# A change to a kernel

A Trainium2 kernel in raw Bass. Each change is traced through the code before it is run; then its result is given, and at the end why.

## The inputs

From the reference program:

~~~python
D_MODEL = 2048
BATCH = 1
SEQ = 256
DEPTH = 2
DEC_BATCH = 8
DEC_SEQ = 8
PAST_LEN = 2048
PAGE_SIZE = 128
N_META = 16
N_EVEN = (DEPTH + 1) // 2
N_ODD = DEPTH // 2
D_A = D_MODEL // 2
H_A = 8
BS_A = D_A // H_A
CONV_A = 4
C_RG = 8.0
D_B = D_MODEL // 2
H_B = 8
DK_B = D_B // H_B
DV_B = D_B // H_B
CHUNK_B = 64
LB_FLOOR = 1e-30
D_C = D_MODEL // 2
GROUP_C = 16
G_C = D_C // GROUP_C
P_C = 64
D_FF = ((8 * D_MODEL // 3 + 127) // 128) * 128
CONV_F = 3
EPS = 1e-6
EVEN_SPLITS = (D_A, D_A, D_B, D_B, D_B, D_B)
EVEN_SPLIT_IDX = tuple(int(v) for v in np.cumsum(EVEN_SPLITS)[:-1])
kernel_name = "hybrid_rglru_hgrn2_s5_convffn_step"
F32 = jnp.float32
~~~

The reference program's inputs, by name, type and shape:

~~~text
x_prompt: float32 [1, 256, 2048]
x_sample: float32 [8, 8, 2048]
state_a_conv: float32 [1, 8, 3, 1024]
state_a_h: float32 [1, 8, 1024]
state_b_S: float32 [1, 8, 8, 128, 128]
state_c_re: float32 [1, 8, 64, 64]
state_c_im: float32 [1, 8, 64, 64]
state_ffn_conv: float32 [2, 8, 2, 5504]
meta_tokens: float32 [16, 2048]
g_mix: float32 [2, 2048]
w_in_e: float32 [1, 2048, 6144]
conv_a_w: float32 [1, 4, 1024]
conv_a_b: float32 [1, 1024]
w_ra: float32 [1, 8, 128, 128]
b_ra: float32 [1, 8, 128]
w_ia: float32 [1, 8, 128, 128]
b_ia: float32 [1, 8, 128]
lam_a: float32 [1, 1024]
lb_logits: float32 [1, 1024]
gn_b: float32 [1, 1024]
w_out_e: float32 [1, 2048, 2048]
w_in_c: float32 [1, 2048, 1024]
lam_re: float32 [1, 64, 64]
lam_im: float32 [1, 64, 64]
log_dt: float32 [1, 64]
bmat_re: float32 [1, 64, 64, 16]
bmat_im: float32 [1, 64, 64, 16]
cmat_re: float32 [1, 64, 16, 64]
cmat_im: float32 [1, 64, 16, 64]
d_skip: float32 [1, 1024]
w_glu_v: float32 [1, 1024, 2048]
w_glu_g: float32 [1, 1024, 2048]
g_ffn: float32 [2, 2048]
w_up: float32 [2, 2048, 5504]
w_gate: float32 [2, 2048, 5504]
conv_f_w: float32 [2, 3, 5504]
conv_f_b: float32 [2, 5504]
w_down: float32 [2, 5504, 2048]
g_final: float32 [2048]
~~~

## The kernel

This version passes the check below. Parts that the changes do not touch are left out, as marked.

~~~python
import numpy as np
import concourse.bass as bass
from concourse import mybir
from contextlib import ExitStack
F32 = mybir.dt.float32
F32R = mybir.dt.float32r
ALU = mybir.AluOpType
ACT = mybir.ActivationFunctionType
ds = bass.ds
P = 128
D = 2048
DC = D // P
META, SEQ = 16, 256
TP = META + SEQ
NS, LS = 8, 8
T = TP + NS * LS
DA = D // 2
HEADS = DA // P
FFC = 43
DFF = FFC * P
EPS = 1e-6
C_RG = 8.0
RING = 4
TILE_K = 8
TW = TILE_K * P
PARTS = [(0, 15), (15, 14), (29, 14)]
# ... lines 27 to 33 stand in the diff
UNITS = PCH + NS
POOL_HEAD, DVE_HEAD, ROW_TURNS = 16, 33, 6
BANDS = {7: (0, 1, 2), 8: (3, 4, 5), 9: (6, 7, 8), 10: (9, 10, 11), 11: (12, 13, 14, 15)}
CREDIT = 4
BANK_CREDIT = 3
# ... lines 39 to 47 left out
class Steps:
    def __init__(self, eng, sem):
        self.eng, self.sem, self.base, self.k, self.i, self.per = eng, sem, 0, 0, None, 0
    def then(self, ins):
        ins.then_inc(self.sem, 1)
        self.k += 1
        if self.i is None:
# ... lines 55 to 60 stand in the diff
    def leave(self, end):
        assert self.k == self.per, (self.k, self.per)
        self.base += end * self.per
        self.k, self.i = 0, None
class Phase:
    def __init__(self, name, bodies, tiles, groups, banks, tile0, group0):
        self.name, self.bodies, self.tiles, self.groups, self.banks = name, bodies, tiles, groups, banks
        self.tile0, self.group0 = tile0, group0
    def tile(self, i, j):
        return i * self.tiles + (self.tile0 + j)
# ... lines 71 to 74 left out
    def bank(self, r):
        return r % self.banks
# ... lines 77 to 89 left out
def conv_row_parts(total, own):
    out = []
    for q in range(-(-total // P)):
# ... lines 93 to 95 left out
        if b > own:
            lo = max(a, own)
            out.append((q, lo - a, b - lo, "s", lo - own))
    return out
STORES_A = len(conv_row_parts(216, 24)) + 2
STORES_F = len(conv_row_parts(774, 86))
STORES_C = 4
def build(nc, a, o):
    PH, _ = plan()
    ctx = ExitStack()
    with ctx:
        def sb(name, shape, dt=F32):
            return ctx.enter_context(nc.sbuf_tensor(name, shape, dt))
        def sem(name):
            return ctx.enter_context(nc.semaphore(name))
# ... lines 111 to 118 left out
        rs = sb("rs", [P, T])
# ... lines 120 to 123 left out
        tiny = sb("tiny", [P, 12, HEADS])
# ... lines 125 to 127 left out
        def place(name, shape, at, dt=F32):
# ... lines 129 to 134 left out
        def union(at, *items):
            out = []
            for name, shape in items:
                t, at = place(name, shape, at)
# ... lines 139 to 154 left out
        xs, _ = place("xs", [P, 2, PAIRS, T], 0)
        U5, CTm, BTm, A5, st5, ys5, tmp5, car5, A16 = union(
            at_u, ("U5", [P, 8, T]), ("CTm", [P, 8, 2, P]), ("BTm", [P, 8, 2, P]), ("A5", [P, 2, 2, PAIRS]),
            ("st5", [P, NS, 2, PAIRS]), ("ys5", [P, 2, T]), ("tmp5", [P, 2, 2 * PAIRS * (TP // CH)]), ("car5", [P, 2, PAIRS, TP // CH - 1]), ("A16", [P, 2, 2, PAIRS]))
        fin5, = union(at_u + 4 * (8 * T + 32 * P + 4 * PAIRS + NS * 2 * PAIRS + 2 * T), ("fin5", [P, 1 + NS, 2, PAIRS]))
        io5o, = union(at_u + 4 * (8 * T + 16 * P), ("io5o", [2 * PAIRS, 9, P]))
        r5, CN, CX, Bn, BX, B2, io5, zz = union(
            0, ("r5", [PAIRS, 16, P]), ("CN", [P, 2, 8, P5]), ("CX", [P, 2, 8, P]), ("Bn", [P, 2, PAIRS, C5]),
            ("BX", [P, 2, 8, P]), ("B2", [P, 2, PAIRS, C5]), ("io5", [2 * PAIRS, NS, P]), ("zz", [P, 4, PAIRS]))
        GS, VT = union(at_u, ("GS", [P, T]), ("VT", [P, T]))
        yg, yo = union(at_u, ("yg", [P, 2, T]), ("yo", [P, 3, D]))
        bank = [ctx.enter_context(nc.psum_tensor(f"bank{i}", [P, 512], F32)) for i in range(8)]
# ... lines 167 to 172 stand in the diff
        split = sem("split")
        used = sem("used")
        evac = sem("evac")
        h_hi, h_lo = sem("h_hi"), sem("h_lo")
        act_hi, act_lo = sem("act_hi"), sem("act_lo")
        ssq_added = sem("ssq_added")
        ms_done = sem("ms_done")
        ms_inv = sem("ms_inv")
        rstd = sem("rstd")
        dchain, pchain = sem("dchain"), sem("pchain")
        consts_in, rows_in, x_in = sem("consts_in"), sem("rows_in"), sem("x_in")
        rows_t, rows_c = sem("rows_t"), sem("rows_c")
        x_t, x_c = sem("x_t"), sem("x_c")
        once = sem("once")
        lam_v, lam_a = sem("lam_v"), sem("lam_a")
        out_dma = sem("out_dma")
        sg, sk, bandin, sfx, km = sem("sg"), sem("sk"), sem("bandin"), sem("sfx"), sem("km")
        p_ready, a_ready, a_used = sem("p_ready"), sem("a_ready"), sem("a_used")
        conv_in, ct, xc, gates, gates_read = sem("conv_in"), sem("ct"), sem("xc"), sem("gates"), sem("gates_read")
        aa, th, t_in, mu, b_ready, ga, oa = sem("aa"), sem("th"), sem("t_in"), sem("mu"), sem("b_ready"), sem("ga"), sem("oa")
        kt, tk_copied = sem("kt"), sem("tk_copied")
        row_turn = sem("row_turn")
        u_ready, s_done, inter = sem("u_ready"), sem("s_done"), sem("inter")
        sbg, oo, oms, oinv, osq, ob = sem("sbg"), sem("oo"), sem("oms"), sem("oinv"), sem("osq"), sem("ob")
        wr_in, ss_in, s_out = sem("wr_in"), sem("ss_in"), sem("s_out")
        up_in, cv0, cv2, gelu, prod = sem("up_in"), sem("cv0"), sem("cv2"), sem("gelu"), sem("prod")
        sf_in, sf_t, sf_c = sem("sf_in"), sem("sf_t"), sem("sf_c")
        nc_t, nc_c, nc_v = sem("nc_t"), sem("nc_c"), sem("nc_v")
        in5, a5v, a5a, t5, c5, x5, x5a = (sem(n) for n in ("in5", "a5v", "a5a", "t5", "c5", "x5", "x5a"))
        scan5, scan5p, a16, fs_t, fs_c, y5, y5v, y5g = (sem(n) for n in ("scan5", "scan5p", "a16", "fs_t", "fs_c", "y5", "y5v", "y5g"))
        gsig = sem("gsig")
        yg_done, y_t, y_c = sem("yg_done"), sem("y_t"), sem("y_c")
        block = ctx.enter_context(nc.Block())
        def one(t, c):
            return t[:, ds(c, 1), :].rearrange("p a t -> p (a t)")
        def part(t, c, r):
            return t[:, ds(c, 1), r, :].rearrange("p a t -> p (a t)")
        def col(name, k=0):
            return prm[:, COL[name] + k:COL[name] + k + 1]
        def dcol(name, i, k=0):
            return prm[:, ds(i + (COL[name] + k), 1)]
        def padded(t, start, pitch):
            return t[:, start:start + NS * pitch].rearrange("p (s w) -> p s w", w=pitch)
        def samples(t):
            return t[:, TP:T].rearrange("p (s w) -> p s w", w=LS)
        def bands(t, d):
            return t[:, 0:T].rearrange("p (c w) -> p c w", w=CH)[:, :, d:CH]
# ... lines 220 to 266 stand in the diff
            rowsets = [
                [(a["g_mix"].rearrange("l (c p) -> (l c) p", p=P), 32), (a["g_ffn"].rearrange("l (c p) -> (l c) p", p=P), 32),
                 (flat(a["g_final"]), 16)],
                *[[(a["conv_f_w"].rearrange("l k (c p) -> (l k c) p", p=P)[86 * q:86 * q + 86], 86)] for q in range(3)],
                [(a["conv_f_b"].rearrange("l (c p) -> (l c) p", p=P), 86)],
                [(a["conv_a_w"][0].rearrange("k (c p) -> (k c) p", p=P), 32), (flat(a["conv_a_b"][0]), 8),
                 (a["b_ra"][0], 8), (a["b_ia"][0], 8), (flat(a["lam_a"][0]), 8), (flat(a["lb_logits"][0]), 8),
                 (flat(a["gn_b"][0]), 8), (flat(a["d_skip"][0]), 8)],
# ... lines 275 to 279 left out
            xp, xsm = a["x_prompt"][0], a["x_sample"].rearrange("s t d -> (s t) d")
# ... lines 281 to 289 left out
            def load(ph, i, j, w, k0, kn, c):
                e.wait_ge(split, ph.tile(i, j) + 1)
                e.dma_start(raw[:, j % RING, 0:kn * P].rearrange("p (k n) -> p k n", k=kn),
                            w[k0 * P:(k0 + kn) * P, ds(c, P)].rearrange("(k p) n -> p k n", p=P)) \
                    .then_inc(landed[j % RING], 16)
# ... lines 295 to 302 left out
            def ffn(l):
                for p, (f0, n) in enumerate(PARTS):
# ... lines 305 to 307 left out
                    with e.Fori(0, 8) as i:
                        for j in range(4):
                            k0, kn = halves(n)[j % 2]
# ... lines 311 to 320 left out
        def _(e):
            sc = nc.scalar
            def round_tile(ph, i, j):
                e.wait_ge(landed[j % RING], (ph.slot_use(i, j) + 1) * 16)
                e.wait_ge(used, ph.tile(i, j) + 1 + RING)
                sc.activation(wh[:, j % RING, :], raw[:, j % RING, :], ACT.Copy).then_inc(rounded, 1)
            def hi_of_x(ph, i, r, g, c):
                e.wait_ge(evac, ph.group(i, r) + 1 + BANK_CREDIT)
                sc.activation(part(h, c, 0), one(X, c), ACT.Copy, scale=prm[:, ds(c + g, 1)]).then_inc(h_hi, 1)
            def norm_root(n):
                e.wait_ge(ms_inv, n + 1)
                sc.activation(rs[:], rs[:], ACT.Sqrt).then_inc(rstd, 1)
# ... lines 333 to 385 left out
            def end_of(i, j):
# ... lines 387 to 393 left out
                if j == 5:
                    e.wait_ge(s_done, n * (UNITS + 1))
                    e.dma_start(o["p_b_S"][0, 0, ds(i, 1)].rearrange("a k v -> k (a v)"), SR[:, PCH % 8, :]).then_inc(s_out, 16)
                    e.dma_start(o["s_b_S"][0, :, ds(i, 1)].rearrange("s a k v -> k s (a v)"), SS[:]).then_inc(s_out, 16)
                    e.wait_ge(oinv, n)
                    sc.activation(SB[:], SB[:], ACT.Sqrt).then_inc(osq, 1)
                if j == 6:
                    e.wait_ge(ob, n)
                    sc.activation(part(act, i * 2 + 1, 0), OB[:], ACT.Copy).then_inc(act_hi, 1)
# ... lines 403 to 413 left out
            def store_rows(src, parts, dst_p, dst_s):
                for q, r0, n, whose, to in parts:
                    dst = dst_p if whose == "p" else dst_s
                    e.dma_start(dst[to:to + n], src[r0:r0 + n, q, :]).then_inc(out_dma, 16)
            for q in range(3):
                w = (P, 216 - P, 72)[q]
                e.wait_ge(nc_t, q + 1)
                sc.activation(orow[0:w, q, :], BM[q % 2][0:w, 0:P], ACT.Copy).then_inc(nc_c, 1)
# ... lines 422 to 424 left out
            e.dma_start(o["p_a_h"][0].rearrange("s (c p) -> (s c) p", p=P), orow[0:8, 2, :]).then_inc(out_dma, 16)
            e.dma_start(o["s_a_h"][0].rearrange("s (c p) -> (s c) p", p=P), orow[8:72, 2, :]).then_inc(out_dma, 16)
            def ffn(l, gnext):
                for q in range(6):
                    w = min(P, 688 - q * P)
                    e.wait_ge(sf_t, l * 6 + q + 1)
                    sc.activation(SF.rearrange("p a f -> p (a f)")[:, q * P:q * P + w], BM[q % 2][:, 0:w], ACT.Copy).then_inc(sf_c, 1)
                norm_root(NORMS[f"up{l}0"])
                for p, (f0, n) in enumerate(PARTS):
                    ph = PH[f"up{l}{p}"]
                    cc = l * FFC + f0
                    with e.Fori(0, n) as i:
                        for j in range(4):
                            round_tile(ph, i, j)
                            if j == 1:
                                e.wait_ge(up_in, i + (cc + 1))
                                sc.activation(CV[:, 0:UPW - 2], UP[:, 2:UPW], ACT.Identity,
                                              scale=dcol("conv_f_w", i, (l * 3 + 2) * FFC + f0),
                                              bias=dcol("conv_f_b", i, l * FFC + f0)).then_inc(cv0, 1)
                            if j == 2:
                                e.wait_ge(cv2, i + (cc + 1))
                                sc.activation(CV[:, 0:UPW - 2], CV[:, 0:UPW - 2], ACT.Gelu_apprx_tanh).then_inc(gelu, 1)
                            if j == 3:
                                e.wait_ge(prod, i + (cc + 1))
                                sc.activation(part(act, i, 0), AC[:], ACT.Copy).then_inc(act_hi, 1)
                    ph = PH[f"down{l}{p}"]
                    last = p == len(PARTS) - 1
                    with e.Fori(0, ph.bodies - (last and l == 1)) as i:
                        for j in range(4):
                            round_tile(ph, i, j)
                            if last and gnext is not None and j % 2:
                                hi_of_x(ph, i, j // 2, gnext, i * 2 + j // 2)
                e.wait_ge(out_dma, 16 * (STORES_A if l == 0 else STORES_A + STORES_F + STORES_C))
                for q in range(7):
                    w = min(P, 774 - q * P)
                    e.wait_ge(nc_t, 3 + l * 7 + q + 1)
                    sc.activation(orow[0:w, q, :], BM[q % 2][0:w, 0:P], ACT.Copy).then_inc(nc_c, 1)
                e.wait_ge(nc_c, 3 + l * 7 + 7)
                store_rows(orow, conv_row_parts(774, 86), o["p_f_conv"][l].rearrange("s r (c p) -> (s r c) p", p=P),
# ... lines 464 to 469 stand in the diff
            sc.activation(r5[:, 6, :], r5[:, 5, :], ACT.Exp).then_inc(a5a, 1)
# ... lines 471 to 489 stand in the diff
            e.wait_ge(fs_c, 9)
            for r, (np_, ns_) in enumerate((("p_c_re", "s_c_re"), ("p_c_im", "s_c_im"))):
                e.dma_start(o[np_][0, 0].rearrange("(q g) p -> q (g p)", g=2), io5o[32 * r:32 * r + 32, 0, :]).then_inc(out_dma, 16)
                e.dma_start(o[ns_][0].rearrange("s (q g) p -> q s (g p)", g=2), io5o[32 * r:32 * r + 32, 1:9, :]).then_inc(out_dma, 16)
            ph = PH["glu"]
            with e.Fori(0, ph.bodies) as i:
                for j in range(4):
                    round_tile(ph, i, j)
                    if j % 2:
                        e.wait_ge(used, ph.tile(i, j) + 1 + CREDIT)
                        sc.activation(GS[:], bank[j][:, 0:T], ACT.Sigmoid).then_inc(gsig, 1)
# ... lines 501 to 503 left out
            e.wait_ge(out_dma, 16 * (STORES_A + 2 * STORES_F + STORES_C))
            for c in range(DC):
                e.wait_ge(y_t, c + 1)
                sc.activation(yo[:, 0:2, c * P:(c + 1) * P], bank[c % 2][:, 0:256].rearrange("p (a n) -> p a n", a=2), ACT.Copy)
                sc.activation(yo[0:64, 2, c * P:(c + 1) * P], bank[c % 2][0:64, 256:384], ACT.Copy).then_inc(y_c, 1)
                if c % 4 == 3:
                    c0, c1 = (c - 3) * P, (c + 1) * P
                    e.wait_ge(y_c, c + 1)
                    e.dma_start(o["y_prompt"][0, 0:P, c0:c1], yo[:, 0, c0:c1]).then_inc(out_dma, 16)
                    e.dma_start(o["y_prompt"][0, P:2 * P, c0:c1], yo[:, 1, c0:c1]).then_inc(out_dma, 16)
                    e.dma_start(o["y_sample"].rearrange("s t d -> (s t) d")[:, c0:c1], yo[0:64, 2, c0:c1]).then_inc(out_dma, 16)
            e.wait_ge(out_dma, 16 * (STORES_A + 2 * STORES_F + STORES_C + 12))
            e.wait_ge(s_out, 32 * HEADS + 16)
        @block.gpsimd
        def _(e):
            gp = nc.gpsimd
            st = Steps(e, pchain)
            def square(xc, first):
                if first:
                    gp.tensor_tensor(ssq[:], xc, xc, ALU.mult).then_inc(ssq_added, 1)
                else:
                    st.then(gp.tensor_tensor(sq[:], xc, xc, ALU.mult))
                    gp.tensor_tensor(ssq[:], ssq[:], sq[:], ALU.add).then_inc(ssq_added, 1)
# ... lines 527 to 532 left out
            with e.Fori(0, HEADS) as i:
                n = i + 1
                e.dma_start(WR[:, 0, :], a["w_ra"][0, ds(i, 1)].rearrange("a k n -> k (a n)")).then_inc(wr_in, 16)
                e.dma_start(WR[:, 1, :], a["w_ia"][0, ds(i, 1)].rearrange("a k n -> k (a n)")).then_inc(wr_in, 16)
                st.enter(i, POOL_HEAD)
                e.wait_ge(bandin, n)
                for d in range(CH):
# ... lines 540 to 547 left out
                    e.wait_ge(a_ready, i * CH + (d + 1))
                    gp.tensor_tensor(PB[:, d % 2, 0:NCH * w].rearrange("p (c w) -> p c w", w=w), bands(Q, d),
                                     bands(K, 0) if d == 0 else bands(GG[:, d % 2, :], d), ALU.mult).then_inc(p_ready, 1)
                    if d == 10:
                        e.dma_start(SS[:], a["state_b_S"][0, :, ds(i, 1)].rearrange("s a k v -> k s (a v)")).then_inc(ss_in, 16)
                    if d == 1:
# ... lines 554 to 557 left out
                        for m in range(4):
                            nb = 3 if m < 2 else 2
                            for b in range(nb):
                                c0 = 32 * b + 8 * m
                                ins = gp.tensor_tensor(KM3[:, m, c0:c0 + 8], K[:, 256 + c0:264 + c0], FZ[:, 256 + c0:264 + c0], ALU.mult)
                        ins.then_inc(km, 1)
# ... lines 564 to 566 left out
                gp.tensor_tensor(IG[:, 1:T], IG[:, 1:T], RT[:, 1:T], ALU.mult).then_inc(b_ready, 1)
                st.leave(HEADS)
            def squares(ph, groups, norm):
                e.wait_ge(ms_done, norm)
                st.then(gp.memset(ssq[:], 0.0))
                with e.Fori(0, ph.bodies) as i:
                    st.enter(i, 2)
                    for r in range(2):
                        e.wait_ge(evac, ph.group(i, groups[r]) + 1 + BANK_CREDIT)
# ... lines 576 to 583 left out
            e.wait_ge(act_lo, 2 * HEADS)
# ... lines 585 to 588 left out
            e.wait_ge(evac, PH["win"].group(0, 0) + BANK_CREDIT)
# ... lines 590 to 592 left out
            for r, n in enumerate(("bmat_re", "bmat_im")):
                e.dma_start(Bn[:, r], a[n][0].rearrange("(q g) p c -> (g p) q c", g=2)).then_inc(in5, 16)
            for r, n in enumerate(("cmat_re", "cmat_im")):
                e.dma_start(CN[:, r], a[n][0].rearrange("(j g) c p -> (g c) j p", g=8)).then_inc(in5, 16)
            for r, n in enumerate(("state_c_re", "state_c_im")):
                e.dma_start(io5[32 * r:32 * r + 32], a[n][0].rearrange("s (q g) p -> q s (g p)", g=2)).then_inc(in5, 16)
# ... lines 599 to 605 stand in the diff
            load_past(1)
            squares(PH["glu"], (1, 3), 3)
            squares(PH["down12"], (0, 1), 4)
        @block.vector
        def _(e):
            v = nc.vector
            st = Steps(e, dchain)
            def split_tile(ph, i, j):
                e.wait_ge(rounded, ph.tile(i, j) + 1 + RING)
                v.tensor_tensor(wl[:, j % RING, :], raw[:, j % RING, :], wh[:, j % RING, :].bitcast(F32), ALU.subtract) \
                    .then_inc(split, 1)
            def multiplied(ph, i, j):
                e.wait_ge(used, ph.tile(i, j) + 1 + CREDIT)
            def lo_of_x(c, g, hn):
                e.wait_ge(h_hi, hn)
                hi = part(h, c, 0).bitcast(F32)
                v.scalar_tensor_tensor(out=part(h, c, 1), in0=one(X, c), scalar=prm[:, ds(c + g, 1)], in1=hi,
                                       op0=ALU.mult, op1=ALU.subtract).then_inc(h_lo, 1)
            def norm_inverse(n):
                e.wait_ge(ms_done, n + 1)
                st.then(v.tensor_scalar(rs[:], BO[:, 0:T], 1.0 / D, EPS, ALU.mult, ALU.add))
                v.reciprocal(rs[:], rs[:]).then_inc(ms_inv, 1)
                e.wait_ge(rstd, n + 1)
            v.memset(tiny[:, 11, 0:1], 0.0).then_inc(split, CREDIT)
            v.memset(tiny[:, 11, 1:2], 0.0).then_inc(used, CREDIT)
            v.memset(tiny[:, 11, 2:3], 0.0).then_inc(evac, BANK_CREDIT)
            v.memset(tiny[:, 11, 3:4], 0.0).then_inc(a_ready, 2)
            v.memset(tiny[:, 11, 4:5], 0.0).then_inc(a_used, 2)
            v.memset(tiny[:, 11, 5:6], 0.0).then_inc(s_out, 16)
            v.memset(ones[:], 1.0)
            for c in range(DC):
                e.wait_ge(x_t, c + 1)
                v.tensor_copy(X[:, c, :], bank[c % 2][:, 0:T]).then_inc(x_c, 1)
# ... lines 639 to 648 left out
            for c in range(DC):
                e.wait_ge(h_hi, c + 1)
                v.scalar_tensor_tensor(out=h[:, c, 1, :], in0=X[:, c, :], scalar=col("g_mix", c), in1=h[:, c, 0, :].bitcast(F32),
                                       op0=ALU.mult, op1=ALU.subtract).then_inc(h_lo, 1)
# ... lines 653 to 656 left out
            v.tensor_tensor(tiny[:, 5, :], lb, lb, ALU.subtract).then_inc(lam_v, 1)
# ... lines 658 to 822 left out
            def add_to_x(ph, i, r, j, g, norm):
                c = i * 2 + r
                multiplied(ph, i, j)
                v.tensor_tensor(one(X, c), one(X, c), bank[ph.bank(r)][:, 0:T], ALU.add).then_inc(evac, 1)
# ... lines 827 to 834 left out
            def ffn(l, gnext, norm_next):
# ... lines 836 to 841 left out
                for p, (f0, n) in enumerate(PARTS):
# ... lines 843 to 846 left out
                    with e.Fori(0, n) as i:
                        st.enter(i, 1)
                        for j in range(4):
                            split_tile(ph, i, j)
                            if j == 1:
# ... lines 852 to 854 left out
                                v.tensor_tensor(UPs[:, :, 2:2 + LS], samples(pv), samples(rs), ALU.mult).then_inc(evac, 1)
# ... lines 856 to 863 left out
                                v.scalar_tensor_tensor(out=CV[:, 0:UPW - 2], in0=UP[:, 0:UPW - 2], scalar=w(i, 0),
                                                       in1=CV[:, 0:UPW - 2], op0=ALU.mult, op1=ALU.add).then_inc(cv2, 1)
                            if j == 3:
                                multiplied(ph, i, 3)
                                v.tensor_tensor(GT[:], bank[1][:, 0:T], rs[:], ALU.mult).then_inc(evac, 1)
                                e.wait_ge(evac, ph.group(i, 1) + 1 + BANK_CREDIT)
                                e.wait_ge(gelu, i + (cc + 1))
                                v.tensor_tensor(AC[:, 0:TP], GT[:, 0:TP], CV[:, 0:TP], ALU.mult)
                                v.tensor_tensor(samples(AC), samples(GT), CVs[:, :, 0:LS], ALU.mult).then_inc(prod, 1)
                                e.wait_ge(prod, i + (cc + 1))
                                e.wait_ge(act_hi, i + (slots + 1))
                                v.tensor_tensor(part(act, i, 1), AC[:], part(act, i, 0).bitcast(F32), ALU.subtract).then_inc(act_lo, 1)
                        st.leave(n)
                    ph = PH[f"down{l}{p}"]
                    last = p == len(PARTS) - 1
                    g = gnext if last else None
                    end = last and l == 1
                    with e.Fori(0, ph.bodies - end) as i:
                        for j in range(4):
                            split_tile(ph, i, j)
                            if j % 2:
                                add_to_x(ph, i, j // 2, j, g, norm_next)
                    if end:
                        for r in range(2):
                            add_to_x(ph, ph.bodies - 1, r, 2 * r + 1, None, norm_next)
# ... lines 889 to 894 stand in the diff
            v.tensor_copy(r5[:, 14, 0:1], r5[:, 2, 0:1]).then_inc(a5v, 1)
            e.wait_ge(a5a, 1)
            for g in range(2):
                sl = slice(g * P5, (g + 1) * P5)
                v.tensor_scalar(r5[:, 5, sl], r5[:, 0, sl], r5[:, 3, g:g + 1], None, ALU.mult)
                ins = v.tensor_scalar(r5[:, 7, sl], r5[:, 1, sl], r5[:, 3, g:g + 1], None, ALU.mult)
            ins.then_inc(a5v, 1)
# ... lines 902 to 924 left out
            st.then(v.tensor_tensor(R(8), R(8), R(9), ALU.add))
            st.then(v.tensor_tensor(R(8), R(8), R(14), ALU.mult))
            st.then(v.tensor_tensor(R(9), R(13), R(0), ALU.mult))
            st.then(v.scalar_tensor_tensor(out=R(10), in0=R(12), scalar=-1.0, in1=R(1), op0=ALU.add, op1=ALU.mult))
            st.then(v.tensor_tensor(R(9), R(9), R(10), ALU.subtract))
            v.tensor_tensor(R(9), R(9), R(14), ALU.mult).then_inc(a5v, 1)
            for r in range(2):
                for g in range(2):
# ... lines 933 to 941 stand in the diff
                        multiplied(ph, i, j)
                        v.tensor_tensor(one(U5, i * 2 + j // 2), bank[ph.bank(j // 2)][:, 0:T], rs[:], ALU.mult).then_inc(evac, 1)
            e.wait_ge(t5, 1)
            az = BM[0][:, 0:4 * PAIRS].rearrange("p (k n) -> p k n", k=4)
            v.tensor_copy(A5[:, 0, 0, :], az[:, 0, :])
            v.tensor_copy(A5[:, 0, 1, :], az[:, 0, :])
            v.tensor_scalar(A5[:, 1, 0, :], az[:, 1, :], -1.0, None, ALU.mult)
            v.tensor_copy(A5[:, 1, 1, :], az[:, 1, :])
# ... lines 950 to 961 left out
            v.tensor_scalar(A16[:, 1, 0, :], im, -1.0, None, ALU.mult).then_inc(a16, 1)
# ... lines 963 to 970 left out
            for r in range(2):
                for g in range(2):
                    rowsl = slice(g * P5, (g + 1) * P5)
                    ins = v.tensor_copy(BX[rowsl, r].rearrange("p j (q g c) -> p (j q) g c", q=4, g=2)[:, :, g, :], B2[rowsl, r])
            ins.then_inc(a5v, 1)
            for b in range(8):
                dst = (CTm if b < 4 else BTm)[:, b % 2 * 4:b % 2 * 4 + 4, b % 4 // 2, :]
                e.wait_ge(t5, b + 2)
                v.tensor_copy(dst, BM[(b + 1) % 2][:].rearrange("p (j n) -> p j n", j=4)).then_inc(c5, 1)
            e.wait_ge(t5, 10)
# ... lines 981 to 998 stand in the diff
                for j in range(4):
                    split_tile(ph, i, j)
                    if j % 2:
                        c = i * 2 + j // 2
                        e.wait_ge(gsig, i * 2 + (j // 2 + 1))
                        st.then(v.tensor_tensor(VT[:], bank[j - 1][:, 0:T], GS[:], ALU.mult))
                        v.tensor_tensor(one(X, c), one(X, c), VT[:], ALU.add).then_inc(evac, 2)
                        lo_of_x(c, COL["g_ffn"] + DC, i * 2 + (3 * DC + j // 2 + 1))
                st.leave(ph.bodies)
            ffn(1, None, 4)
            norm_inverse(NORMS["final"])
            for c in range(DC):
                if c >= 2:
                    e.wait_ge(y_t, c - 1)
                v.scalar_tensor_tensor(out=yg[:, c % 2, :], in0=X[:, c, :], scalar=col("g_final", c), in1=rs[:],
                                       op0=ALU.mult, op1=ALU.mult).then_inc(yg_done, 1)
# ... lines 1015 to 1025 stand in the diff
                    ins = pe.matmul(out, wlo, hi, start=False, stop=last and k == kn - 1)
                    if halfway is not None and k == kn // 2 - 1:
                        halfway()
                ins.then_inc(used, 1)
            def free(ph, i, r):
                e.wait_ge(evac, ph.group(i, r) + (1 + BANK_CREDIT - ph.banks))
            def from_h(k0):
                return lambda k: (h[:, k0 + k, 0, :], h[:, k0 + k, 1, :])
            def from_act(k0):
                return lambda k: (act[:, k0 + k, 0, :], act[:, k0 + k, 1, :])
# ... lines 1036 to 1046 left out
            for c in range(DC):
                if c >= 2:
                    e.wait_ge(x_c, c - 1)
                for t in range(3):
                    n = (P, P, T - 2 * P)[t]
                    ins = pe.transpose(bank[c % 2][:, t * P:t * P + n], xin[0:n, t, c * P:(c + 1) * P], ident[0:n, 0:n])
                ins.then_inc(x_t, 1)
# ... lines 1054 to 1057 left out
            def band(i, d):
                w = CH - d
                e.wait_ge(p_ready, i * CH + (d + 1))
                e.wait_ge(a_used, i * CH + (d + 1))
                pe.matmul(BA[d % 2][:, 0:NCH * w], ones[:], PB[:, d % 2, 0:NCH * w], start=True, stop=True).then_inc(a_ready, 1)
            def updates(i, b):
# ... lines 1064 to 1068 left out
                for u in range(4 * b, min(4 * b + 4, UNITS)):
# ... lines 1070 to 1077 left out
                    if row not in (None, r0):
                        ins.then_inc(row_turn, 1)
                        e.wait_ge(row_turn, i * ROW_TURNS + (b + 1))
                    row = r0
                    for m, k in enumerate(vers):
                        ins = pe.matmul(out, TK[r0:r0 + rn, k, :], TV[r0:r0 + rn, t, :], start=m == 0, stop=m == len(vers) - 1)
                ins.then_inc(u_ready, 1)
# ... lines 1085 to 1092 left out
            def head(i, ended):
                n = i + 1
                for j in range(12):
# ... lines 1096 to 1103 left out
                    if j == 8:
                        e.wait_ge(km, n)
                        for k in range(4):
                            ins = pe.transpose(BM[0][:, k * P:(k + 1) * P], KM[:, k % 2, k // 2 * P:(k // 2 + 1) * P], ident[:])
                        ins.then_inc(kt, 1)
                        for k in range(4):
                            ins = pe.transpose(BM[1][0:80, k * P:(k + 1) * P], KM3[:, k, 0:80], ident[:])
                        ins.then_inc(kt, 1)
                        for k in range(3):
                            w = min(P, T - k * P)
                            ins = pe.transpose(BO[0:w, k * P:(k + 1) * P], V[:, k * P:k * P + w], ident[:])
                        ins.then_inc(kt, 1)
# ... lines 1116 to 1142 left out
            e.wait_ge(act_lo, 2 * HEADS)
# ... lines 1144 to 1154 left out
            def ffn(l):
# ... lines 1156 to 1161 left out
                mean_squares(NORMS[f"up{l}0"])
                e.wait_ge(h_lo, DC * (2 if l == 0 else 4))
                for p, (f0, n) in enumerate(PARTS):
                    ph = PH[f"up{l}{p}"]
                    with e.Fori(0, n) as i:
# ... lines 1167 to 1173 stand in the diff
                        for j in range(4):
# ... lines 1175 to 1181 stand in the diff
                    w = min(P, 774 - q * P)
                    if q >= 2:
                        e.wait_ge(nc_c, 3 + l * 7 + q - 1)
                    pe.transpose(BM[q % 2][0:w, 0:P], flat[:, q * P:q * P + w], ident[:]).then_inc(nc_t, 1)
            ffn(0)
            mean_squares(NORMS["win"])
            e.wait_ge(h_lo, 3 * DC)
            ph = PH["win"]
            with e.Fori(0, ph.bodies) as i:
# ... lines 1191 to 1196 left out
            for k, r in enumerate((12, 13, 8, 9)):
                ins = pe.transpose(BM[0][:, k * PAIRS:(k + 1) * PAIRS], r5[:, r, :], ident[0:PAIRS, 0:PAIRS])
            ins.then_inc(t5, 1)
            for b in range(8):
# ... lines 1201 to 1205 left out
                for k in range(4):
                    ins = pe.transpose(BM[(b + 1) % 2][:, k * P:(k + 1) * P], src[:, b % 2 * 4 + k, :], ident[:])
                ins.then_inc(t5, 1)
            e.wait_ge(c5, 8)
            e.wait_ge(in5, 16 * 9)
            for s in range(NS):
                ins = pe.transpose(BM[1][:, s * 64:(s + 1) * 64], io5[:, s, :], ident[0:64, 0:64])
            ins.then_inc(t5, 1)
            e.wait_ge(evac, PH["glu"].group(0, 0) + BANK_CREDIT)
            e.wait_ge(c5, 10)
            for k in range(PAIRS):
                j, q = k // 4, k % 4
                for r in range(2):
                    if k >= 2:
# ... lines 1220 to 1235 stand in the diff
                pe.transpose(BM[s % 2][0:2 * PAIRS, 0:P], fin5[:, s].rearrange("p r q -> p (r q)"), ident[:]).then_inc(fs_t, 1)
            e.wait_ge(act_lo, 16 + FFC + 8)
            ph = PH["glu"]
# ... lines 1239 to 1245 stand in the diff
                e.wait_ge(yg_done, c + 1)
                if c >= 2:
                    e.wait_ge(y_c, c - 1)
                for t, (t0, n) in enumerate(((META, P), (META + P, P), (TP, NS * LS))):
                    ins = pe.transpose(bank[c % 2][0:n, t * P:(t + 1) * P], yg[:, c % 2, t0:t0 + n], ident[:])
                ins.then_inc(y_t, 1)
_INS = ["x_prompt", "x_sample", "state_a_conv", "state_a_h", "state_b_S", "state_c_re", "state_c_im", "state_ffn_conv",
        "meta_tokens", "g_mix", "w_in_e", "conv_a_w", "conv_a_b", "w_ra", "b_ra", "w_ia", "b_ia", "lam_a", "lb_logits",
        "gn_b", "w_out_e", "w_in_c", "lam_re", "lam_im", "log_dt", "bmat_re", "bmat_im", "cmat_re", "cmat_im", "d_skip",
# ... lines 1255 to 1274 left out
~~~

## The check

Each version is built for the chip and then run in the instruction-level simulator with its race detector on. The run must end, and the outputs must be finite and agree with the reference within bounds. A version can fail by a data race, a semaphore race, a deadlock, NaN or inf, wrong values, a read of memory that it has not written, or a refusal by the build. The simulator fills memory that was never written with NaN and refuses most reads of bytes that still belong to an earlier tile.

## Change 1, to the kernel above

~~~diff
--- before.py
+++ after.py
@@ -27,7 +27,8 @@
 G5, C5, P5 = 64, 16, 64
 PAIRS = G5 // 2
 CH = 16
-POOL_PAIRS = 8
+POOL_PAIRS = 12
+MID_PAIR = 22
 DEAD = META - 2
 NCH = T // CH
 PCH = TP // CH
@@ -55,6 +56,15 @@
             self.eng.wait_ge(self.sem, self.base + self.k)
         else:
             self.eng.wait_ge(self.sem, self.i * self.per + (self.base + self.k))
+    def mark(self, ins):
+        ins.then_inc(self.sem, 1)
+        self.k += 1
+        return self.k
+    def need(self, k):
+        if self.i is None:
+            self.eng.wait_ge(self.sem, self.base + k)
+        else:
+            self.eng.wait_ge(self.sem, self.i * self.per + (self.base + k))
     def enter(self, i, per, first=0):
         self.base += self.k - first * per
         self.k, self.i, self.per = 0, i, per
@@ -167,6 +177,7 @@
         BA = (bank[3], bank[4])
         BM = (bank[5], bank[6])
         BO = bank[7]
+        YORDER = (0, 1, 2, 3, 4, 5, 6, 7)
         YBANK = (0, 1, 2, 3, 4, 7, 0, 1)
         landed = [sem(f"landed{s}") for s in range(RING)]
         rounded = sem("rounded")
@@ -220,47 +231,56 @@
         XAs, CTs = padded(XA, 3 + TP, 3 + LS), padded(CT, 3 + TP, 3 + LS)
         UPs, CVs = padded(UP, 2 + TP, 2 + LS), padded(CV, 2 + TP, 2 + LS)
         NORMS = {"head": 0, "up00": 1, "win": 2, "up10": 3, "final": 4}
-        def scan_pairs(eng, st, q0, q1):
-            nq, n = q1 - q0, TP // CH
+        def scan_pairs(eng, st, groups):
+            n = TP // CH
             def step(coef, prev, cur, cols, add_to=None):
-                if cols == 1:
-                    A = lambda k: coef[:, k, :, q0:q1]
-                    m = lambda k: tmp5[:, k, 2 * n * q0:2 * n * q0 + 2 * nq].rearrange("p (r q) -> p r q", r=2)
-                else:
-                    A = lambda k: coef[:, k, :, q0:q1].unsqueeze(3).to_broadcast([P, 2, nq, cols])
-                    m = lambda k: tmp5[:, k, 2 * n * q0:2 * n * q0 + 2 * nq * cols].rearrange("p (r q c) -> p r q c", r=2, q=nq)
-                eng.tensor_tensor(m(0), A(0), prev, ALU.mult)
-                eng.tensor_tensor(m(1)[:, 0], A(1)[:, 0], prev[:, 1], ALU.mult)
-                st.then(eng.tensor_tensor(m(1)[:, 1], A(1)[:, 1], prev[:, 0], ALU.mult))
-                if add_to is None:
-                    st.then(eng.tensor_tensor(m(0), m(0), m(1), ALU.add))
-                    st.then(eng.tensor_tensor(cur, cur, m(0), ALU.add))
-                else:
-                    st.then(eng.tensor_tensor(cur, m(0), m(1), ALU.add))
-                    st.then(eng.tensor_tensor(add_to, add_to, cur, ALU.add))
-            xp = xs[:, :, q0:q1, 0:TP].rearrange("p r q (c w) -> p r q c w", w=CH)
-            xsm = xs[:, :, q0:q1, TP:T].rearrange("p r q (s w) -> p r q s w", w=LS)
+                def A(k, g):
+                    c = coef[:, k, :, g[0]:g[1]]
+                    return c if cols == 1 else c.unsqueeze(3).to_broadcast([P, 2, g[1] - g[0], cols])
+                def m(k, g):
+                    nq = g[1] - g[0]
+                    t = tmp5[:, k, 2 * n * g[0]:2 * n * g[0] + 2 * nq * cols]
+                    return t.rearrange("p (r q) -> p r q", r=2) if cols == 1 else t.rearrange("p (r q c) -> p r q c", r=2, q=nq)
+                start, products, sums = st.k, [], []
+                for x, g in enumerate(groups):
+                    st.need(start - (len(groups) - 1 - x))
+                    p = prev(g)
+                    eng.tensor_tensor(m(0, g), A(0, g), p, ALU.mult)
+                    eng.tensor_tensor(m(1, g)[:, 0], A(1, g)[:, 0], p[:, 1], ALU.mult)
+                    products.append(st.mark(eng.tensor_tensor(m(1, g)[:, 1], A(1, g)[:, 1], p[:, 0], ALU.mult)))
+                for x, g in enumerate(groups):
+                    st.need(products[x])
+                    to = m(0, g) if add_to is None else cur(g)
+                    sums.append(st.mark(eng.tensor_tensor(to, m(0, g), m(1, g), ALU.add)))
+                for x, g in enumerate(groups):
+                    st.need(sums[x])
+                    to, more = (cur(g), m(0, g)) if add_to is None else (add_to(g), cur(g))
+                    st.mark(eng.tensor_tensor(to, to, more, ALU.add))
+            per = 3 * len(groups)
+            xp = lambda g: xs[:, :, g[0]:g[1], 0:TP].rearrange("p r q (c w) -> p r q c w", w=CH)
+            xsm = lambda g: xs[:, :, g[0]:g[1], TP:T].rearrange("p r q (s w) -> p r q s w", w=LS)
             at = lambda v, w: v[:, :, :, :, ds(w, 1)].rearrange("p r q c a -> p r q (c a)")
-            step(A5, st5.rearrange("p s r q -> p r q s")[:, :, q0:q1], xsm[:, :, :, :, 0], NS)
+            step(A5, lambda g: st5.rearrange("p s r q -> p r q s")[:, :, g[0]:g[1]], lambda g: xsm(g)[:, :, :, :, 0], NS)
             with st.eng.Fori(0, LS - 1) as i:
-                st.enter(i, 3)
-                step(A5, at(xsm, i), at(xsm, i + 1), NS)
+                st.enter(i, per)
+                step(A5, lambda g: at(xsm(g), i), lambda g: at(xsm(g), i + 1), NS)
                 st.leave(LS - 1)
             with st.eng.Fori(0, CH - 1) as i:
-                st.enter(i, 3)
-                step(A5, at(xp, i), at(xp, i + 1), n)
+                st.enter(i, per)
+                step(A5, lambda g: at(xp(g), i), lambda g: at(xp(g), i + 1), n)
                 st.leave(CH - 1)
-            last = lambda c: xs[:, :, q0:q1, ds(c * CH + (CH - 1), 1)].rearrange("p r q a -> p r (q a)")
+            last = lambda g, c: xs[:, :, g[0]:g[1], ds(c * CH + (CH - 1), 1)].rearrange("p r q a -> p r (q a)")
             with st.eng.Fori(0, n - 1) as i:
-                st.enter(i, 3)
-                step(A16, last(i), last(i + 1), 1)
+                st.enter(i, per)
+                step(A16, lambda g: last(g, i), lambda g: last(g, i + 1), 1)
                 st.leave(n - 1)
-            car = car5[:, :, q0:q1]
-            step(A5, xp[:, :, :, 0:n - 1, CH - 1], car, n - 1, xp[:, :, :, 1:n, 0])
+            car = lambda g: car5[:, :, g[0]:g[1]]
+            step(A5, lambda g: xp(g)[:, :, :, 0:n - 1, CH - 1], car, n - 1, lambda g: xp(g)[:, :, :, 1:n, 0])
             with st.eng.Fori(0, CH - 2) as i:
-                st.enter(i, 3)
-                step(A5, car, car, n - 1, at(xp, i + 1)[:, :, :, 1:n])
+                st.enter(i, per)
+                step(A5, car, car, n - 1, lambda g: at(xp(g), i + 1)[:, :, :, 1:n])
                 st.leave(CH - 2)
+            st.need(st.k)
         @block.sync
         def _(e):
             flat = lambda x: x.rearrange("(c p) -> c p", p=P)
@@ -464,6 +484,10 @@
                            o["s_f_conv"][l].rearrange("s r (c p) -> (s r c) p", p=P))
             ffn(0, COL["g_mix"] + DC)
             norm_root(NORMS["win"])
+            ph = PH["win"]
+            with e.Fori(0, 2) as i:
+                for j in range(4):
+                    round_tile(ph, i, j)
             e.wait_ge(a5v, 1)
             sc.activation(r5[:, 3, 0:2], r5[:, 2, 0:2], ACT.Exp).then_inc(a5a, 1)
             e.wait_ge(a5v, 2)
@@ -471,19 +495,20 @@
             e.wait_ge(a5v, 3)
             sc.activation(r5[:, 10, :], r5[:, 9, :], ACT.Sin)
             sc.activation(r5[:, 11, :], r5[:, 9, :], ACT.Sin, scale=0.5).then_inc(a5a, 1)
-            ph = PH["win"]
-            with e.Fori(0, ph.bodies) as i:
+            with e.Fori(2, ph.bodies) as i:
                 for j in range(4):
                     round_tile(ph, i, j)
             for k in range(PAIRS):
                 for r in range(2):
                     e.wait_ge(x5, 2 * k + r + 1)
                     sc.activation(xs[:, r, k, :], (BA if k % 2 == 0 else BM)[r][:, 0:T], ACT.Copy).then_inc(x5a, 1)
-            for c in range(8):
-                e.wait_ge(y5v, c + 1)
-                sc.activation(ys5[:, c % 2], ys5[:, c % 2], ACT.Gelu_apprx_tanh).then_inc(y5g, 1)
-                e.wait_ge(y5g, c + 1)
-                sc.activation(act[:, c, 0, :], ys5[:, c % 2], ACT.Copy).then_inc(act_hi, 1)
+            for k, c in enumerate(YORDER):
+                e.wait_ge(y5v, k + 1)
+                sc.activation(ys5[:, k % 2], ys5[:, k % 2], ACT.Gelu_apprx_tanh).then_inc(y5g, 1)
+                e.wait_ge(y5g, k + 1)
+                if k == 0:
+                    e.wait_ge(y5, 2)
+                sc.activation(act[:, c, 0, :], ys5[:, k % 2], ACT.Copy).then_inc(act_hi, 1)
             for s in range(9):
                 e.wait_ge(fs_t, s + 1)
                 sc.activation(io5o[:, s, :], BM[s % 2][0:2 * PAIRS, 0:P], ACT.Copy).then_inc(fs_c, 1)
@@ -599,7 +624,7 @@
             e.wait_ge(a16, 1)
             e.wait_ge(c5, 10)
             e.wait_ge(x5a, 2 * POOL_PAIRS)
-            scan_pairs(gp, st, 0, POOL_PAIRS)
+            scan_pairs(gp, st, [(0, POOL_PAIRS // 2), (POOL_PAIRS // 2, POOL_PAIRS)])
             gp.memset(tmp5[:, 0, 0:1], 0.0).then_inc(scan5p, 1)
             e.wait_ge(y5v, 8)
             e.wait_ge(out_dma, 16 * (STORES_A + STORES_F + STORES_C))
@@ -889,6 +914,14 @@
                 v.tensor_copy(NCF[:, 0, 0, 0:1], NCF[:, 0, 0, 0:1]).then_inc(nc_v, 1)
             ffn(0, COL["g_mix"] + DC, 2)
             norm_inverse(NORMS["win"])
+            e.wait_ge(out_dma, 16 * (STORES_A + STORES_F))
+            ph = PH["win"]
+            with e.Fori(0, 2) as i:
+                for j in range(4):
+                    split_tile(ph, i, j)
+                    if j % 2:
+                        multiplied(ph, i, j)
+                        v.tensor_tensor(one(U5, i * 2 + j // 2), bank[ph.bank(j // 2)][:, 0:T], rs[:], ALU.mult).then_inc(evac, 1)
             R = lambda k: r5[:, k, :]
             e.wait_ge(in5, 16 * 9)
             v.memset(BX[:], 0.0)
@@ -933,9 +966,7 @@
                     ins = v.tensor_scalar(CX[:, r].rearrange("p j (g x) -> p j g x", g=2)[:, :, g, :], CN[:, r],
                                           masks[:, 2 * r + g:2 * r + g + 1], None, ALU.mult)
             ins.then_inc(a5v, 1)
-            e.wait_ge(out_dma, 16 * (STORES_A + STORES_F))
-            ph = PH["win"]
-            with e.Fori(0, ph.bodies) as i:
+            with e.Fori(2, ph.bodies) as i:
                 for j in range(4):
                     split_tile(ph, i, j)
                     if j % 2:
@@ -981,18 +1012,19 @@
             v.tensor_copy(st5.rearrange("p s r k -> p (s r k)"), BM[1][:]).then_inc(c5, 1)
             e.wait_ge(c5, 10)
             e.wait_ge(x5a, 2 * PAIRS)
-            scan_pairs(v, st, POOL_PAIRS, PAIRS)
+            scan_pairs(v, st, [(POOL_PAIRS, MID_PAIR), (MID_PAIR, PAIRS)])
+            v.memset(tiny[:, 11, 6:7], 0.0).then_inc(scan5, 1)
             e.wait_ge(scan5p, 1)
             v.tensor_copy(fin5[:, 0], xs[:, :, :, TP - 1])
             v.tensor_copy(fin5[:, 1:1 + NS].rearrange("p s r q -> p r q s"), xs[:, :, :, TP + LS - 1:T:LS]).then_inc(scan5, 1)
-            for c in range(8):
-                if c >= 2:
-                    e.wait_ge(act_lo, 16 + FFC + c - 1)
-                e.wait_ge(y5, c + 1)
-                v.scalar_tensor_tensor(out=ys5[:, c % 2], in0=U5[:, c, :], scalar=col("d_skip", c), in1=bank[YBANK[c]][:, 0:T],
+            for k, c in enumerate(YORDER):
+                if k >= 2:
+                    e.wait_ge(act_lo, 16 + FFC + k - 1)
+                e.wait_ge(y5, k + 1)
+                v.scalar_tensor_tensor(out=ys5[:, k % 2], in0=U5[:, c, :], scalar=col("d_skip", c), in1=bank[YBANK[k]][:, 0:T],
                                        op0=ALU.mult, op1=ALU.add).then_inc(y5v, 1)
-                e.wait_ge(act_hi, 16 + FFC + c + 1)
-                v.tensor_tensor(act[:, c, 1, :], ys5[:, c % 2], act[:, c, 0, :].bitcast(F32), ALU.subtract).then_inc(act_lo, 1)
+                e.wait_ge(act_hi, 16 + FFC + k + 1)
+                v.tensor_tensor(act[:, c, 1, :], ys5[:, k % 2], act[:, c, 0, :].bitcast(F32), ALU.subtract).then_inc(act_lo, 1)
             ph = PH["glu"]
             with e.Fori(0, ph.bodies) as i:
                 st.enter(i, 2)
@@ -1015,11 +1047,11 @@
         @block.tensor
         def _(e):
             pe = nc.tensor
-            def tile(ph, i, j, kn, x, b, first, last, halfway=None):
+            def tile(ph, i, j, kn, x, b, first, last, halfway=None, t0=0):
                 e.wait_ge(split, ph.tile(i, j) + 1 + CREDIT)
-                slot, out = j % RING, bank[b][:, 0:T]
+                slot, out = j % RING, bank[b][:, t0:T]
                 for k in range(kn):
-                    hi, lo = x(k)
+                    hi, lo = (half[:, t0:T] for half in x(k))
                     whi, wlo = wh[:, slot, k * P:(k + 1) * P], wl[:, slot, k * P:(k + 1) * P]
                     pe.matmul(out, whi, hi, start=first and k == 0, stop=False)
                     pe.matmul(out, whi, lo, start=False, stop=False)
@@ -1167,7 +1199,7 @@
                         for j in range(4):
                             if j % 2 == 0:
                                 free(ph, i, j // 2)
-                            tile(ph, i, j, 8, from_h(8 * (j % 2)), ph.bank(j // 2), j % 2 == 0, j % 2 == 1)
+                            tile(ph, i, j, 8, from_h(8 * (j % 2)), ph.bank(j // 2), j % 2 == 0, j % 2 == 1, None, l * DEAD)
                     e.wait_ge(act_lo, 16 + l * 8 + l * FFC + f0 + n)
                     ph = PH[f"down{l}{p}"]
                     with e.Fori(0, ph.bodies) as i:
@@ -1175,7 +1207,7 @@
                             k0, kn = halves(n)[j % 2]
                             if j % 2 == 0:
                                 free(ph, i, j // 2)
-                            tile(ph, i, j, kn, from_act(k0), ph.bank(j // 2), j % 2 == 0, j % 2 == 1)
+                            tile(ph, i, j, kn, from_act(k0), ph.bank(j // 2), j % 2 == 0, j % 2 == 1, None, l * DEAD)
                 flat = NCF.rearrange("p s r f -> p (s r f)")
                 e.wait_ge(nc_v, l + 1)
                 for q in range(7):
@@ -1220,16 +1252,20 @@
                         e.wait_ge(x5a, 2 * (k - 2) + r + 1)
                     pe.matmul((BA if k % 2 == 0 else BM)[r][:, 0:T], BTm[32 * q:32 * q + 32, j, r, :],
                               U5[32 * q:32 * q + 32, j, :], start=True, stop=True).then_inc(x5, 1)
-            e.wait_ge(scan5, 1)
-            e.wait_ge(scan5p, 1)
-            for c in range(8):
-                if c >= 6:
-                    e.wait_ge(y5v, c - 5)
+            e.wait_ge(x5a, 2 * PAIRS)
+            for k, c in enumerate(YORDER):
+                if k == 0:
+                    e.wait_ge(scan5p, 1)
+                if k == POOL_PAIRS // 4:
+                    e.wait_ge(scan5, 1)
+                if k >= 6:
+                    e.wait_ge(y5v, k - 5)
                 for q in range(4):
                     for r in range(2):
-                        ins = pe.matmul(bank[YBANK[c]][32 * q:32 * q + 32, 0:T], CTm[:, c, r, 32 * q:32 * q + 32],
+                        ins = pe.matmul(bank[YBANK[k]][32 * q:32 * q + 32, 0:T], CTm[:, c, r, 32 * q:32 * q + 32],
                                         xs[:, r, 4 * c + q, :], start=r == 0, stop=r == 1)
                 ins.then_inc(y5, 1)
+            e.wait_ge(scan5, 2)
             for s in range(9):
                 if s >= 2:
                     e.wait_ge(fs_c, s - 1)
@@ -1239,7 +1275,7 @@
             with e.Fori(0, ph.bodies) as i:
                 for j in range(4):
                     free(ph, i, j)
-                    tile(ph, i, j, 8, from_act(0), j, True, True)
+                    tile(ph, i, j, 8, from_act(0), j, True, True, None, DEAD)
             ffn(1)
             mean_squares(NORMS["final"])
             for c in range(DC):
~~~

### Trace

1. The diff, hunk by hunk.
- Constants: `POOL_PAIRS` 8 to 12, `MID_PAIR = 22`.
- `Steps`: new `mark` and `need` on `dchain`/`pchain`.
- `YORDER`, the identity order.
- `scan_pairs`: two interleaved pair groups over xs, tmp5, car5.
- ACT: two win bodies rounded before the S5 setup; Y loop indexed by k; extra `y5` wait.
- Pool: two groups of six pairs.
- DVE: `out_dma` wait and two win bodies moved forward; win loop from 2; scan groups (12,22),(22,32); extra `scan5` increment.
- PE: `tile` gets `t0`; layer-1 up/down and glu use `DEAD`; Y waits split between `scan5p` and `scan5`; `scan5` 2 before the fin5 transposes.

2. `Steps` arithmetic. In a loop, `enter(i, 6)` folds k into base and sets k=0. A step marks two products (1,2), two sums (3,4), two finals (5,6), so the assertion in `leave` holds, 6 = 6. Trip 0, group 0 waits base-1; trip 3 waits 18+base-1; the last trip of the 15-trip loop (i=14) waits 84+base-1. Each value is the preceding step's fifth mark, its group-0 final. Group 1 waits `start`, the sixth mark. After `leave`, base grows by 6 times the trips, so the next step's start-1 has the same meaning.

3. Is a product able to overwrite a temporary still in use? m(0,g) was last read by the previous final of g (in the carry steps by the previous sum of g), and m(1,g) by the previous sum of g; both precede the mark waited on. The sum waits `products[x]`, the third product of that group. The two unmarked products precede it on the same engine; each Q7 core serves the queue in order and completion needs all eight cores, so the third product's completion covers them on Pool, and the Trainium skill's VectorE page calls that queue strict in-order. The Pool warning that consecutive instructions are no barrier is met by a semaphore wait at every dependent stage.

4. The carry section has `prev` and `cur` both equal to car. The sum overwrites car only after its products are complete. The final reads car, and the following trip waits for that final before its products, so the next overwrite follows. The chunk carry has `last(i+1)` updated by the final and read next trip after that same wait. Closed.

5. Do groups collide in tmp5? n=17, and a group starts at 34*g0. Starts are 0 and 204 on Pool, 408 and 748 on DVE; the widest extents end at 204, 408, 748, 1088. The tile's row is 2*32*17 = 1088. Sample steps use only 8 columns and stay inside. car5 and xs are sliced by pair. Disjoint.

6. Scan start: Pool waits `x5a` 24, which is pairs 0 to 11 with both r, exactly its range. DVE waits 64. The first `need` may be one lower than before, but A5, st5 and A16 are covered by the `c5`, `a16` and `x5a` waits printed around it.

7. Scan end: `st.need(st.k)` outside the loop waits base, all finals. Pool then signals `scan5p`; DVE writes tiny index 6 of 8 and signals `scan5` to 1. Is fin5, placed over tmp5, written early? Its offset skips U5, CTm, BTm, A5, st5, ys5 and lands on tmp5. DVE waits `scan5p` after finishing its own scan, so both users of tmp5 are done. `scan5` reaches 2 after the fin5 copies, and the transposes wait for 2.

8. Y matmuls: k=0,1,2 read pairs 0 to 11 after `scan5p`. k=3 reads pairs 12 to 15 and waits `scan5` 1 at `POOL_PAIRS // 4` = 3. k=7 reads 28 to 31, covered. Banks are 0,1,2,3,4,7,0,1. Banks 3 and 4 are BA, read by ACT until `x5a` 64, now waited explicitly; banks 0 to 2 follow the printed evac wait before the x5 matmuls. k=6 waits `y5v` 1, the read of bank 0; k=7 waits 2.

9. Can the ACT wait `y5` 2 hang? PE k=1 has no wait beyond `scan5p`; y5 reaches 2 without ACT. DVE starts ys5 after the fin5 copies, so any act bytes placed over xs are not written before those reads. Against later Y matmuls, the order is the former one or stronger. The placement of act is left out.

10. Win reorder. ACT issues its ffn(0) stores, then norm_root, then rounds bodies 0 and 1. DVE waits `rstd`, then `out_dma` for those stores, then splits. PE consumes both bodies through ordinary `split`, `used` and `evac` counts. DVE then enters setup, ACT then answers `a5v`. Neither engine waits on the other's later part. Pool's in5 loads wait on `evac` at group (0,0) of win, which ffn(0) alone satisfies. Eight tiles plus (bodies-2)*4 give the former total, in the same order, with the same tile formulae.

11. A count to resolve: `round_tile` waits `used` at tile+1+RING, while the printed DVE credit is CREDIT = 4. Any further credits or the start of `tile0` lie in left-out lines; both loops use the same affine expression with unchanged absolute i, so splitting the range moves no threshold.

12. Are U5 bytes free in the first two bodies? The `out_dma` wait moved ahead with them, so the orow stores are over. Setup writes r5, BX, CX in the region at 0, 10368 floats, below the xs end where at_u tiles follow the printed layout. rs is not written by the printed setup. The left-out setup lines decide nothing printed otherwise.

13. `t0=14`: output and moving operands are 322 columns, starting at byte 56, aligned to four; stationary operands unchanged. `halfway` receives None and t0 the tenth argument. Do readers of `bank[...][:, 0:T]` meet unwritten columns 0 to 13? In glu, banks 0 to 3 were written at full T by Y (four 32-partition strips). In layer 1 they still hold those finite values. The Trainium skill's PSUM page says a first matmul clears bits across its bank but leaves unwritten bytes readable. So stale finite numbers, not NaN.

14. Do wrong columns reach an output? X columns 0 to 13 collect stale Y products. Mean squares are per column. Prompt tokens start at column 16; a three-tap convolution needs 14 and 15, both computed. Column 14's final value is wrong through taps 12 and 13, but nothing follows layer 1's FFN except y from META=16 on. Sample columns use their own padding. The S5 state was taken from xs before glu. Repeated additions of a bounded stale value remain finite, and rs normalises the column.

15. Weighing: no fault was followed to a failure. The riskiest new access is the read of PSUM columns 0 to 13 behind a trimmed matmul, closed by Y's `bank[YBANK[k]][32 * q:32 * q + 32, 0:T]`, and for the values by META - 2. The second is the early Y start, closed by `x5a` 64 and the `scan5` wait at k=3. The forecast is a pass, with some doubt left by the hidden layout.

Verdict before the run: it passes the check (chance of passing: 82 in 100).

### Result

The version passed the check.

## Why change 1 passed

A near version failed with a data race:

~~~text
PsumBankConflict: PSUM bank conflict (core 0): PE WRITE(bank3) and the earlier Activation READ(bank3) both use PSUM bank 3, partitions 0-31, and nothing orders them: the earlier instruction is Activation instruction #853 and engine PE is only synchronized with Activation instructions through #852.
Prior Instruction I-1803 : ACT Activation wait:S[x5]>=61 out=[dt.float32@xs_91_set+10080:[[21504, 128], [1, 336]]] in=[dt.float32@bank3_set:[[512, 128], [1, 336]], 0, 1, 0] func=ActivationFunctionType.Copy  update:S[x5a]++1
[cut]
~~~

From that version to this one (the hunks that bear on the fault; 6 others are left out):

~~~diff
--- before.py
+++ after.py
@@ -28,6 +28,6 @@
 PAIRS = G5 // 2
 CH = 16
-POOL_PAIRS = 8
-MID_PAIR = 20
+POOL_PAIRS = 12
+MID_PAIR = 22
 DEAD = META - 2
 NCH = T // CH
@@ -994,12 +1012,10 @@
             v.tensor_copy(st5.rearrange("p s r k -> p (s r k)"), BM[1][:]).then_inc(c5, 1)
             e.wait_ge(c5, 10)
-            e.wait_ge(x5a, 2 * MID_PAIR)
-            scan_pairs(v, st, POOL_PAIRS, MID_PAIR)
+            e.wait_ge(x5a, 2 * PAIRS)
+            scan_pairs(v, st, [(POOL_PAIRS, MID_PAIR), (MID_PAIR, PAIRS)])
             v.memset(tiny[:, 11, 6:7], 0.0).then_inc(scan5, 1)
-            e.wait_ge(x5a, 2 * PAIRS)
-            scan_pairs(v, st, MID_PAIR, PAIRS)
             e.wait_ge(scan5p, 1)
             v.tensor_copy(fin5[:, 0], xs[:, :, :, TP - 1])
-            v.tensor_copy(fin5[:, 1:1 + NS].rearrange("p s r q -> p r q s"), xs[:, :, :, TP + LS - 1:T:LS]).then_inc(scan5, 2)
+            v.tensor_copy(fin5[:, 1:1 + NS].rearrange("p s r q -> p r q s"), xs[:, :, :, TP + LS - 1:T:LS]).then_inc(scan5, 1)
             for k, c in enumerate(YORDER):
                 if k >= 2:
@@ -1237,9 +1253,10 @@
                     pe.matmul((BA if k % 2 == 0 else BM)[r][:, 0:T], BTm[32 * q:32 * q + 32, j, r, :],
                               U5[32 * q:32 * q + 32, j, :], start=True, stop=True).then_inc(x5, 1)
+            e.wait_ge(x5a, 2 * PAIRS)
             for k, c in enumerate(YORDER):
-                if k in (0, 5):
-                    e.wait_ge(scan5, 1 + k // 5)
-                if k == 3:
+                if k == 0:
                     e.wait_ge(scan5p, 1)
+                if k == POOL_PAIRS // 4:
+                    e.wait_ge(scan5, 1)
                 if k >= 6:
                     e.wait_ge(y5v, k - 5)
~~~

The tightest place is the Y product at k=3. `YBANK[3]` is 3, and bank 3 is `BA[0]`, which ACT empties into xs for even pairs. Here PE first executes `e.wait_ge(x5a, 2 * PAIRS)`, 64, so every ACT copy is complete. At k=3 it also waits `scan5` 1, which DVE raises only after its own `x5a` 64 wait and both groups' scans. Bank 3 is therefore ordered twice.

The near version had neither. Its `x5` loop last waited `x5a` 60. Its first `scan5` increment followed only `2 * MID_PAIR` = 40, and `scan5p` only 16. Bank 4 at k=4 was exposed the same way; its `scan5` 2 wait stood at k=5.

The message fits: ACT waits `x5` 61 = 2*30+1, and xs offset 10080 = 30*336, so it is pair 30, r=0, reading bank 3. Instruction #852 is likely pair 29, r=1, the copy that makes 60. The PE write is likely the k=3 product.

The original kernel was protected because PE waited `scan5` and `scan5p` before any Y, and `scan5` stood behind DVE's 64. The rule, that two engines may not touch one PSUM bank and quadrant unordered, is in the message and on the Trainium skill's PSUM page.

On a chip. No chip run of this version is shown, and a pass in the simulator leaves that open.

The trace in hindsight. Step 8 decided it: "now waited explicitly" names the exact read that the near version left unordered. It omits that `scan5` 1 at k=3 gives the same order again, and it gives no reason for bank 7 at k=5.

One citation is false. Step 3: "VectorE page calls that queue strict in-order"; "strict FIFO" for these queues stands on the PSUM and TensorE pages. Step 9's "no wait beyond `scan5p`" and "without ACT" pass over the `x5a` 64 wait before the loop; ACT raises that count before its own Y loop, so the conclusion that nothing hangs still holds.

The counts in steps 2, 5, 12 and 13 recount correctly, among them 84, 1088, 10368 and 322. Steps 9, 11 and 12 rest partly on left-out placement, the start of `tile0` and setup; step 13's layer-1 bank history needs the left-out plan. The pass settles those doubts for the simulator.

To carry over. When a change lets PE start before a whole scan has finished, list each PSUM bank it reuses and find the wait covering the last access of that bank by each other engine, not merely the data the product needs.
